# A change to a kernel

A Trainium2 kernel in raw Bass. Each change is traced through the code before it is run; then its result is given, and at the end why.

## The inputs

From the reference program:

~~~python
D_MODEL = 1024
BATCH = 1
SEQ = 512
DEPTH = 1
CHUNK = 64
SGU_BLOCK = 128
D_A = 1024
A_GROUPS = 8
A_GROUP_DIM = D_A // A_GROUPS
D_B = 1024
POOL_WINDOWS = (2, 4, 8, 16)
B_GROUPS = len(POOL_WINDOWS)
B_GROUP_DIM = D_B // B_GROUPS
D_C = 1024
CONV_WIDTH = 3
N_BRANCH = 3
SPLIT_SIZES = (D_A, D_A, D_A, D_B, D_B, D_C, D_C, D_C, D_C, N_BRANCH * D_MODEL)
N_IN = sum(SPLIT_SIZES)
SPLIT_OFFSETS = tuple(int(o) for o in np.cumsum(SPLIT_SIZES)[:-1])
RMS_EPS = 1e-6
LN_EPS = 1e-5
DEPTH_2 = 2
N_EVEN = (DEPTH_2 + 1) // 2
N_ODD = DEPTH_2 // 2
EPS = 1e-6
W_A = 1024
S5_GROUP = 16
S5_GROUPS = W_A // S5_GROUP
S5_STATE = 64
S5_DT_MIN = 1e-3
S5_DT_MAX = 1e-1
W_B = 1024
CONV_K = 31
EV_INNER = W_A + W_B
EV_IN = 2 * W_A + 3 * W_B
GLA_HEADS = 4
GLA_DV = 2048
GLA_DK = GLA_DV // 2
GLA_HK = GLA_DK // GLA_HEADS
GLA_HV = GLA_DV // GLA_HEADS
GLA_LOWRANK = 16
GLA_TAU = 16.0
GLA_CHUNK = 64
OD_IN = 2 * GLA_DK + 2 * GLA_DV + GLA_LOWRANK
_drawn_inputs = setup_inputs
def setup_inputs(seed=0):
    out = dict(first_inputs(seed))
    for name, value in second_inputs(seed + 1).items():
        if name != "x":
            out[name + "_2"] = value
    return out
def setup_inputs(seed=0):
    import zlib
    import numpy as np
    out = dict(_drawn_inputs(seed))
    spreads = {}
    factors = {'sgu_ln_g': 4.017,
     'sgu_ln_b': 8.0,
     'sgu_b': 3.22,
     'pool_b': 8.0,
     'conv_b': 8.0,
     's5_lambda_re_2': 200.0,
     's5_b_glu_2': 8.0,
     'conv_ln_b_2': 3.204,
     's5_lambda_im_2': 28.376,
     's5_log_dt_2': 30.528,
     's5_b_re_2': 38.88,
     's5_b_im_2': 39.656,
     's5_c_re_2': 39.024,
     's5_c_im_2': 38.84}
    for name, (base, spread) in spreads.items():
        noise = np.random.default_rng([zlib.crc32(name.encode()), seed]).standard_normal(out[name].shape)
        drawn = base * np.exp(spread * noise) if base else spread * noise
        out[name] = __import__('jax').numpy.asarray(drawn.astype(out[name].dtype))
    for name, factor in factors.items():
        out[name] = (out[name] * factor).astype(out[name].dtype)
    return out
~~~

## The kernel

This version passes the check below. Parts that the changes do not touch are left out, as marked.

~~~python
from contextlib import ExitStack
import numpy as np
import concourse.bass as bass
from concourse import mybir
F32 = mybir.dt.float32
F32R = mybir.dt.float32r
U32 = mybir.dt.uint32
ALU = mybir.AluOpType
ACT = mybir.ActivationFunctionType
P = 128
SEQ = 512
D = 1024
KT = D // P
TT = SEQ // P
NC = 512
RING = 4
SGU_GROUPS = 8
CHUNK = 64
POOL_WINDOWS = (2, 4, 8, 16)
PPAD = 16
CONV_K = 31
# ... lines 22 to 31 left out
HEADS = 4
HK = 256
HV = 512
LOWRANK = 16
GLA_TAU = 16.0
GCH = SEQ // CHUNK
# ... lines 38 to 48 left out
def _add(name, chunks=0, side=0, a=0, d=0, lo=None):
# ... lines 50 to 122 left out
def dve_after(name, k=0):
    i = NAMES.index(name)
    return _sum(4, i) + (k if k else JOBS[i][4])
# ... lines 126 to 147 stand in the diff
class Order:
    def __init__(self, eng, sem):
        self.eng, self.sem, self.n, self.base = eng, sem, 0, 0
    def inc(self, instruction):
        instruction.then_inc(self.sem, 1)
        self.n += 1
        return self.n
    def wait(self, n=None):
        self.eng.wait_ge(self.sem, self.base + (self.n if n is None else n))
def three_branch_s5_gla_kernel(nc, a, out):
    ctx = ExitStack()
    with ctx:
        def sem(name):
            return ctx.enter_context(nc.semaphore(name))
        at = {}
# ... lines 163 to 173 left out
        def put(name, where, shape, dt=F32, skip=0):
            return nc.alloc_sbuf_tensor_at(name, [P, *shape], dt, offset=at[where] + skip, align_bytes=4)
        WR = put("WR", "WR", [RING, 2, NC])
        WH = put("WH", "WH", [RING, 2, NC], F32R)
        WL = put("WL", "WL", [RING, 2, NC], F32R)
        HH = put("HH", "HH", [KT, SEQ], F32R)
        HL = put("HL", "HL", [KT, SEQ], F32R)
        YH = put("YH", "YH", [KT, SEQ], F32R)
        YL = put("YL", "YL", [KT, SEQ], F32R)
        ident = put("ident", "ident", [P])
        PRM = put("PRM", "PRM", [8 * N_VEC])
        TMP = put("TMP", "TMP", [2, NC])
        XN0 = put("XN0", "R1", [TT, D])
        V = put("V", "R1", [TT, D])
        CH = put("CH", "R1", [KT, PPAD + SEQ])
        U = put("U", "R2", [KT, SEQ])
        X = put("X", "R3", [TT, D])
        WIN = put("WIN", "R3", [3, PPAD + SEQ])
# ... lines 192 to 218 left out
        STAT = put("STAT", "SMALL", [4, 4], skip=272)
        BNA = put("BNA", "SMALL", [4, 2], skip=336)
# ... lines 221 to 243 left out
        SEG2 = put("SEG2", "R5", [2, PAIRS, SEG], skip=2048)
        FIX = put("FIX", "R5", [2, FB, SEG - 1, SEG_CH - 1])
        PROW0 = put("PROW0", "R6", [D], skip=4096)
        S = put("S", "YH", [2, PAIRS, NCH])
        YT = put("YT", "HH", [T4, D])
        YO = put("YO", "R2", [TT, D])
        YO2 = put("YO2", "R2", [TT, D])
        QK = put("QK", "R1", [4, SEQ])
        BC = put("BC", "R1", [2, SEQ], skip=8192)
        ET = put("ET", "R1", [2, SEQ], skip=12288)
        LWR = put("LWR", "R4", [KT, LOWRANK], skip=8192)
        LWH = put("LWH", "R4", [KT, P], F32R)
# ... lines 256 to 262 stand in the diff
        RR = put("RR", "R5", [4, SEQ], skip=8192)
        ATS = put("ATS", "R6", [TT, P])
        CMASK = put("CMASK", "R6", [P], skip=2048)
        SMASK = put("SMASK", "R6", [2 * SEQ], skip=2560)
# ... lines 267 to 276 stand in the diff
        d_wt = nc.dram_tensor("d_wt", [P, 2, PAIRS, P], F32, kind="Internal").ap()
        d_g = nc.dram_tensor("d_g", [P, 2, PAIRS, P], F32, kind="Internal").ap()
        d_tm = nc.dram_tensor("d_tm", [P, PAIRS, P], F32, kind="Internal").ap()
        d_x1 = nc.dram_tensor("d_x1", [SEQ, D], F32, kind="Internal").ap()
        w_loaded = [sem(f"w_loaded{i}") for i in range(RING)]
        w_hi, w_lo, weights_used = sem("w_hi"), sem("w_lo"), sem("weights_used")
        banks_act, banks_dve, side_done = sem("banks_act"), sem("banks_dve"), sem("side_done")
        act_seq, dve_seq, pool_seq = sem("act_seq"), sem("dve_seq"), sem("pool_seq")
        h_hi, h_lo, y_hi, y_lo = sem("h_hi"), sem("h_lo"), sem("y_hi"), sem("y_lo")
        x_in, prm_in, lam_in, c_in, b_in, sg_in, ln_in, d_in, bs_in = (sem(n) for n in (
            "x_in_unused", "prm_in", "lam_in", "c_in", "b_in", "sg_in", "ln_in", "d_in", "bs_in"))
        pw_in, x_again, frow_in, wt_in, vt_in, t6_in, x1_out, x1_in, prow0_in = (sem(n) for n in (
            "pw_in", "x_again", "frow_in", "wt_in", "vt_in", "t6_in", "x1_out", "x1_in", "prow0_in"))
        s5_out, zeros_out = sem("s5_out"), sem("zeros_out")
        x_in = [sem(f"x_in{t}") for t in range(TT)]
        zeroed = sem("zeroed")
        consts = sem("consts")
        sq0, std0, xn0 = sem("sq0"), sem("std0"), sem("xn0")
        v_std, v_done = sem("v_std"), sem("v_done")
        m_acc, sq_used, ke_done = sem("m_acc"), sem("sq_used"), sem("ke_done")
        lam_exp, lam_ang, lam_sin, lam_den, lam_rec = (sem(n) for n in (
            "lam_exp", "lam_ang", "lam_sin", "lam_den", "lam_rec"))
        pool_g, pool_w, pool_t = sem("pool_g"), sem("pool_w"), sem("pool_t")
        pool_rep = sem("pool_rep")
        sgw_masked = sem("sgw_masked")
        tmp_free = sem("tmp_free")
        ya_ready, d_ready, yb_ready, pads = sem("ya_ready"), sem("d_ready"), sem("yb_ready"), sem("pads")
        cpads = sem("cpads")
        x1_done, xn1, sq1, std1, sq2, std2 = (sem(n) for n in (
            "x1_done", "xn1", "sq1", "std1", "sq2", "std2"))
        states, conv_done = sem("states"), sem("conv_done")
        carried, states_fixed = sem("carried"), sem("states_fixed")
# ... lines 309 to 320 stand in the diff
        def col(name, kt, n=1):
            c = 8 * VEC[name] + kt
            return PRM[:, c:c + n]
        def tokens(dram):
            return dram.rearrange("(t p) d -> p t d", p=P)
        def correction(b, ri, q, slot):
            seg = S[:, :, FB * b:FB * b + FB, :].rearrange("p r g (s j) -> p r g s j", j=SEG_CH)
            shape = [P, FB, SEG - 1, SEG_CH - 1]
            return (FIX[:, slot], seg[:, ri, :, 1:SEG, 0:SEG_CH - 1],
                    TAB[:, q, FB * b:FB * b + FB, 0:SEG_CH - 1].unsqueeze(2).to_broadcast(shape),
                    seg[:, ri ^ q, :, 0:SEG - 1, SEG_CH - 1:SEG_CH].to_broadcast(shape),
# ... lines 332 to 336 left out
        def _(sp):
# ... lines 338 to 340 left out
            rows = [("pool_b", 1), ("pool_scale", 1), ("conv_w", 3), ("conv_b", 1), ("norm_pre_2", 2), ("s5_b_glu_2", 1),
                    ("conv_b_2", 1), ("conv_ln_g_2", 1), ("conv_ln_b_2", 1), ("conv_b_pw_2", 1)]
            r0 = 8
            for name, n in rows:
                src = a[name][0] if name == "conv_w" else a[name]
# ... lines 346 to 351 left out
            def halves_out(dst, src, which):
                for g in range(2):
                    half = slice(64 * g, 64 * g + 64)
                    sp.dma_start(dst[half, :, half], src(half)).then_inc(which, 16)
            def chunk(n, src, first=False):
                slot = n % RING
# ... lines 358 to 360 left out
            def c_tables():
                for i, name in enumerate(("s5_c_re_2", "s5_c_im_2")):
                    src = a[name][0].rearrange("(t r g) p n -> r g p t n", r=8, g=2)
# ... lines 364 to 366 left out
            def unit(name, src, col0):
                for q in range(4):
                    chunk(chunks_before(name) + q, src[q * 2 * P:(q + 1) * 2 * P, col0:col0 + NC])
            def section(name, src, col0, rows=D):
                n0 = chunks_before(name + ".0")
                per = rows // (2 * P)
# ... lines 373 to 379 left out
                with sp.Fori(0, 2) as u:
                    for q in range(per):
                        slot = q % RING
# ... lines 383 to 389 left out
            for m in (d_wt[:, 0], d_wt[:, 1], d_g[:, 0], d_g[:, 1], d_tm):
                for g in range(2):
                    rows, cols = slice(64 * g, 64 * g + 64), slice(64 - 64 * g, P - 64 * g)
# ... lines 393 to 450 left out
            sp.wait_ge(weights_used, used_after("b_z2.1"))
# ... lines 452 to 456 left out
            sp.dma_start(X1[:, :, :], tokens(d_x1)).then_inc(x1_in, 16)
            sp.wait_ge(tmp_free, 32)
            sp.dma_start(PROW0[:, :], a["norm_post_2"][0:1, :].broadcast_to([P, D])).then_inc(prow0_in, 16)
# ... lines 460 to 487 stand in the diff
            sp.wait_ge(fin_out, 16)
        @block.gpsimd
        def _(pool):
            seq = Order(pool, pool_seq)
            pool.memset(TMP[:, :, :], 0.0).then_inc(zeroed, 1)
            for i, name in enumerate(("s5_b_re_2", "s5_b_im_2")):
                pool.dma_start(BRAW[:, i, :, :], a[name][0].rearrange("(r g) n q -> (g n) r q", g=2)).then_inc(b_in, 16)
            seq.inc(pool.memset(ident[:, :], 0.0))
# ... lines 496 to 680 left out
            pool.wait_ge(x2_done, 4)
            seq.inc(pool.memset(CMASK[:, :], 1.0))
            seq.inc(pool.memset(ATS[:, :, :], 0.0))
# ... lines 684 to 686 left out
            seq.inc(pool.affine_select(out=CMASK[:, :], in_=CMASK[:, :], compare_op=ALU.is_ge, fill=0.0, base=0,
                                       pattern=[[1, P]], channel_multiplier=-1))
            seq.inc(pool.memset(SMASK[:, :].rearrange("p (c t) -> p c t", t=CHUNK)[:, :, 0:1], 0.0))
# ... lines 690 to 696 stand in the diff
            state = {"unit": 0, "hi": 0, "y": 0}
            lam = LS
            act.dma_start(lam[:, 0, :], a["s5_lambda_re_2"][0].rearrange("(r g) n -> (g n) r", g=2)).then_inc(lam_in, 16)
# ... lines 700 to 703 left out
            def split(units=1):
                for _u in range(units):
                    if state["unit"] >= len(UNITS):
                        return
                    name = UNITS[state["unit"]]
                    for n in range(chunks_before(name), used_after(name)):
                        act.wait_ge(w_loaded[n % RING], 16 * (n // RING + 1))
                        if n >= RING:
                            act.wait_ge(weights_used, n - RING + 1)
                        act.activation(WH[:, n % RING, :, :], WR[:, n % RING, :, :], ACT.Copy).then_inc(w_hi, 1)
# ... lines 714 to 772 left out
            act.activation(GNI[:, :, 0, :], bank("c_t", 1).rearrange("p (r q) -> p r q", q=S5_GROUP), ACT.Copy,
                           scale=-1.0).then_inc(banks_act, 1)
# ... lines 775 to 938 left out
            for u in range(2):
                if u:
                    split()
                for m in range(4):
                    kt = 4 * u + m
                    act.wait_ge(banks_dve, dve_after(f"pw.{u}", m + 1))
                    act.activation(HH[:, kt, :], BZ[:, kt, :], ACT.Copy).then_inc(h_hi, 1)
# ... lines 946 to 949 left out
            rms(lambda t: X1[:, t, :], TT, lambda t: XN2[:, t, :], lambda t: act.wait_ge(x2_done, t + 1), sq4, std4)
# ... lines 951 to 953 left out
            act.dma_start(LWR[:, :, :], a["od_w_in_2"][0][:, 6 * D:6 * D + LOWRANK].rearrange("(k p) n -> p k n", p=P)).then_inc(lw_in, 16)
            act.wait_ge(lw_in, 16)
# ... lines 956 to 987 stand in the diff
                for m in range(2):
                    seq.wait(m + 3)
                    act.activation(ET[:, m, :], ET[:, m, :], ACT.Ln, bias=1.0).then_inc(e_abs, 1)
                act.wait_ge(g_scan, h * 2 + 1)
                act.activation(ET[:, :, :], BC[:, :, :], ACT.Exp, scale=1.0 / GLA_TAU).then_inc(e_q, 1)
                act.activation(DEC[:, :, :], BC[:, :, :].rearrange("p k (c t) -> p k c t", t=CHUNK)[:, :, :, CHUNK - 1],
                               ACT.Exp, scale=1.0 / GLA_TAU).then_inc(dec_in, 1)
                act.wait_ge(qd_done, h + 1)
# ... lines 996 to 1023 stand in the diff
            seq = Order(dve, dve_seq)
            state = {"unit": 0, "via": 0}
            def split(units=1):
                for _u in range(units):
                    if state["unit"] >= len(UNITS):
                        return
                    name = UNITS[state["unit"]]
                    for n in range(chunks_before(name), used_after(name)):
                        s = n % RING
                        dve.wait_ge(w_hi, n + 1)
                        dve.tensor_tensor(WL[:, s, :, :], WR[:, s, :, :], WH[:, s, :, :].bitcast(F32),
                                          ALU.subtract).then_inc(w_lo, 1)
                    state["unit"] += 1
            def done(job):
                dve.wait_ge(weights_used if job in UNITS else side_done,
# ... lines 1039 to 1142 left out
            def windows(k):
                w = POOL_WINDOWS[k]
                for kt in (2 * k, 2 * k + 1):
                    dve.wait_ge(banks_act, act_after(f"b_p.{kt // 4}", kt % 4 + 1))
                    src, step = CH[:, kt, :], 1
                    slot = 0
                    while step < w:
                        seq.inc(dve.tensor_tensor(WIN[:, slot, PPAD:], src[:, PPAD:], src[:, PPAD - step:PPAD - step + SEQ], ALU.add))
                        src, slot, step = WIN[:, slot, :], slot ^ 1, 2 * step
# ... lines 1152 to 1277 left out
            def convolve(n):
                for kt, k, s in todo[conv["i"]:conv["i"] + n]:
# ... lines 1280 to 1284 left out
                    else:
                        seq.wait(conv[s])
                        last = k == CONV_K - 1
# ... lines 1288 to 1325 left out
            for i in range(2):
                for m in range(4):
                    kt = 4 * i + m
                    dve.wait_ge(y_hi, 24 + kt + 1)
                    src = bank(f"y_t.{i}", m).rearrange("p (t c) -> p t c", t=T4)
# ... lines 1331 to 1387 left out
            for t in range(TT):
                seq.inc(dve.scalar_tensor_tensor(YO[:, t, :], YO[:, t, :], STAT[:, 3, t:t + 1], PROW0[:, :], ALU.mult, ALU.mult))
            for t in range(TT):
                seq.wait(seq.n - TT + 1 + t)
                dve.tensor_tensor(X1[:, t, :], X1[:, t, :], YO[:, t, :], ALU.add).then_inc(x2_done, 1)
            dve.wait_ge(std4, 1)
            rstd(1)
            for t in range(TT):
                dve.tensor_scalar(XN2[:, t, :], X1[:, t, :], STAT[:, 3, t:t + 1], None, ALU.mult).then_inc(xn2, 1)
            dve.memset(LWH[:, :, :].bitcast(F32), 0.0).then_inc(lw_zero, 1)
            dve.memset(LWL[:, :, :].bitcast(F32), 0.0).then_inc(lw_zero, 1)
            turned("u2_t.0", 0, "norm_pre1", 5)
# ... lines 1400 to 1478 stand in the diff
            dve.wait_ge(prow1_in, 16)
            for t in range(TT):
                seq.inc(dve.scalar_tensor_tensor(YO2[:, t, :], YO2[:, t, :], STAT[:, 3, t:t + 1], PROW1[:, :], ALU.mult, ALU.mult))
            for t in range(TT):
                seq.wait(seq.n - TT + 1 + t)
                dve.tensor_tensor(YO2[:, t, :], X1[:, t, :], YO2[:, t, :], ALU.add).then_inc(fin, 1)
        @block.tensor
        def _(pe):
            state = {"n": 0}
            def free(name, skip=True):
# ... lines 1489 to 1493 left out
                    pe.wait_ge(banks_act, _sum(3, i - 1))
                if _sum(4, i - 1):
                    pe.wait_ge(banks_dve, _sum(4, i - 1))
# ... lines 1497 to 1510 stand in the diff
                                    st, mv = tok(x, m), w[:, s, kk, :]
                                else:
                                    st, mv = w[:, s, kk, m * P:(m + 1) * P], x
                                mm = pe.matmul(out_banks[m], st, mv, start=(kt == 0 and i == 0), stop=(kt == 2 * per - 1 and i == 2))
                    mm.then_inc(weights_used, 1)
# ... lines 1516 to 1523 left out
            H, Y = acts_of(HH, HL), acts_of(YH, YL)
            def section(name, acts, r, rows=False, tok=tile, per=4, units=(0, 1)):
                for u in units:
                    job = f"{name}.{u}"
                    free(job)
                    unit(chunks_before(job), [bank(job, m) for m in range(4)], acts, r if u == 0 else (lambda kt: None),
                         rows, tok, per=per)
            def run(names, acts, r):
# ... lines 1532 to 1534 left out
                n0 = chunks_before(names[0] + ".0")
# ... lines 1536 to 1577 left out
            for i in range(4):
                free(f"w_t.{i}")
                for r in range(8):
                    for m in range(4):
                        ri, g = m // 2, m % 2
                        half = slice(64 * g, 64 * g + 64)
# ... lines 1584 to 1595 left out
            for i in range(2):
                free(f"k.{i}")
                for r in range(8):
                    for m in range(4):
                        oc, g = 2 * i + m // 2, m % 2
                        pr, half = 8 * oc + r, slice(64 * g, 64 * g + 64)
# ... lines 1602 to 1697 left out
            section("ev_a", H, ready(h_lo, 3), rows=True, units=(1,))
            section("pw", Y, ready(y_lo, 4))
            section("ev_b", H, ready(h_lo, 4), rows=True)
# ... lines 1701 to 1703 left out
            pe.wait_ge(lw_lo, 1)
            pe.wait_ge(h_lo, 48)
            for kt in range(KT):
# ... lines 1707 to 1782 stand in the diff
    from concourse import mybir as _mybir
    from concourse.bass_utils import run_bass_kernel_spmd as _run
# ... lines 1785 to 1790 left out
    out = nc.dram_tensor("out_0_dram", (1, SEQ, D), _mybir.dt.float32, kind="ExternalOutput").ap()
# ... lines 1792 to 1794 left out
~~~

## The check

Each version is built for the chip and then run in the instruction-level simulator with its race detector on. The run must end, and the outputs must be finite and agree with the reference within bounds. A version can fail by a data race, a semaphore race, a deadlock, NaN or inf, wrong values, a read of memory that it has not written, or a refusal by the build. The simulator fills memory that was never written with NaN and refuses most reads of bytes that still belong to an earlier tile.

## Change 1, to the kernel above

~~~diff
--- before.py
+++ after.py
@@ -126,22 +126,16 @@
 UNITS = [j[0] for j in JOBS if j[1]]
 N_STATIC = _sum(1, len(JOBS))
 HEAD_CHUNKS = 16
-HDVE, HACT, HST, HD0, HS0 = 18, 14, 13, 5, 1
-HSEQ_ACT, HSEQ_DVE = 4, 1
-HS_D, HS_I = {0: HS0 + 4}, {}
-_n = HS0 + 4
-for _c in range(GCH):
-    if _c + 1 < GCH - 1:
-        _n += 1
-        HS_D[_c + 1] = _n
-    if _c:
-        _n += 1
-        HS_I[_c] = _n
-HS_O = [HS_I[2 * _t + 1] for _t in range(TT)]
-HS_OT = [_n + _m + 1 for _m in range(4)]
-HSIDE = _n + 4 - HS0
-def st_after(c):
-    return 1 + 2 * c
+V_AT, R_AT, QK_AT = 0, 4, 8
+HST = 5
+HSEQ_ACT, HSEQ_DVE = 4, 12
+def out_at(last):
+    return QK_AT if last else QK_AT + 4
+def head_base(h):
+    return h * HEAD_CHUNKS + (N_STATIC + 4)
+def loaded(h, at, last=False):
+    before = 16 * (N_STATIC // RING) + 32
+    return h * 80 + before + {V_AT: 16, R_AT: 32, QK_AT: 48 if last else 64, QK_AT + 4: 80}[at]
 W_IN = {n: i * D for i, n in enumerate(
     ["a_u", "a_v", "a_z", "b_p", "b_z", "c_h", "c_b", "c_c", "c_z", "g0", "g1", "g2"])}
 EV_IN = {n: i * D for i, n in enumerate(["a_in", "a_z2", "b_val", "b_gate", "b_z2"])}
@@ -256,7 +250,7 @@
         LWL = put("LWL", "R4", [KT, P], F32R, skip=4096)
         QD = put("QD", "R4", [2, SEQ])
         KE = put("KE", "R4", [2, SEQ], skip=4096)
-        KDC = put("KDC", "R4", [2, SEQ], skip=8192)
+        KD1 = put("KD1", "R4", [2, TT, CHUNK], skip=8192)
         KTK = put("KTK", "R4", [TT, 2, P], skip=12288)
         PROW1 = put("PROW1", "R4", [D])
         V2 = put("V2", "R5", [TT, HV])
@@ -267,10 +261,13 @@
         GU = put("GU", "R6", [HK], skip=6656)
         LR = put("LR", "TMP", [SEQ])
         DEC = put("DEC", "TMP", [2, GCH], skip=2048)
+        DD = put("DD", "TMP", [2, TT], skip=2112)
         OH = put("OH", "YH", [4, SEQ], F32R)
         OL = put("OL", "YH", [4, SEQ], F32R, skip=8192)
         ST = put("ST", "YL", [2, 2, HV])
         ON = put("ON", "YL", [TT, HV], skip=8192)
+        KX = put("KX", "YL", [2, SEQ], skip=8192)
+        QX = put("QX", "YL", [2, SEQ], skip=12288)
         PS = ctx.enter_context(nc.psum_tensor("PS", [P, 8, NC], F32))
         def bank(name, m):
             return PS[:, 4 * (NAMES.index(name) % 2) + m, :]
@@ -309,12 +306,17 @@
         ya_final, z_cent, z_sq, z_norm, z_act, ones_in = (sem(n) for n in (
             "ya_final", "z_cent", "z_sq", "z_norm", "z_act", "ones_in"))
         sq3, std3, x2_done, sq4, std4, xn2 = (sem(n) for n in ("sq3", "std3", "x2_done", "sq4", "std4", "xn2"))
-        lw_in, lw_zero, lw_hi, lw_lo, gla_consts, y2_zero = (sem(n) for n in (
-            "lw_in", "lw_zero", "lw_hi", "lw_lo", "gla_consts", "y2_zero"))
+        lw_in, lw_zero, lw_hi, lw_lo, gla_consts = (sem(n) for n in (
+            "lw_in", "lw_zero", "lw_hi", "lw_lo", "gla_consts"))
         gu_in = sem("gu_in")
-        e_abs, g_scan, e_q, e_ke, e_d, dec_in, qd_done, kd_done = (sem(n) for n in (
-            "e_abs", "g_scan", "e_q", "e_ke", "e_d", "dec_in", "qd_done", "kd_done"))
-        hd_side, hd_act, hd_dve = sem("hd_side"), sem("hd_act"), sem("hd_dve")
+        e_abs, g_scan, e_q, e_ke, e_d, dec_in, qd_done, kx_done, qx_done = (sem(n) for n in (
+            "e_abs", "g_scan", "e_q", "e_ke", "e_d", "dec_in", "qd_done", "kx_done", "qx_done"))
+        lr_out, g_out, kt_out, sc_out, d_out, o_out, ot_out = (sem(n) for n in (
+            "lr_out", "g_out", "kt_out", "sc_out", "d_out", "o_out", "ot_out"))
+        qk_copied, v_copied, r_copied, kt_copied = (sem(n) for n in (
+            "qk_copied", "v_copied", "r_copied", "kt_copied"))
+        g_read, ats_copied, on_done, y2_add = (sem(n) for n in (
+            "g_read", "ats_copied", "on_done", "y2_add"))
         o_sq, o_std, o_f, o_hi, o_lo, rr_in, st_done = (sem(n) for n in (
             "o_sq", "o_std", "o_f", "o_hi", "o_lo", "rr_in", "st_done"))
         sq5, std5, fin, fin_out, prow1_in = sem("sq5"), sem("std5"), sem("fin"), sem("fin_out"), sem("prow1_in")
@@ -460,28 +462,40 @@
             section("pw", a["conv_w_pw_2"][0], 0)
             section("ev_b", ev_out[D:2 * D, :], 0)
             od_in, od_out = a["od_w_in_2"][0], a["od_w_out_2"][0]
-            with sp.Fori(0, HEADS) as h:
-                def head_chunk(j, pieces):
-                    slot = j % RING
-                    sp.wait_ge(w_lo, h * HEAD_CHUNKS + (N_STATIC + j - RING + 1))
-                    for c0, width, src in pieces:
-                        sp.dma_start(WR[:, slot, :, c0:c0 + width],
-                                     src.rearrange("(k p) n -> p k n", p=P)).then_inc(w_loaded[slot], 16)
+            def head_chunk(n, j, pieces):
+                sp.wait_ge(w_lo, n + (j - RING + 1))
+                for c0, width, src in pieces:
+                    sp.dma_start(WR[:, j % RING, :, c0:c0 + width],
+                                 src.rearrange("(k p) n -> p k n", p=P)).then_inc(w_loaded[j % RING], 16)
+            def in_rows(q, col, width):
+                return od_in[q * 2 * P:(q + 1) * 2 * P, bass.ds(col, width)]
+            def qk_in(n, h):
                 for q in range(4):
-                    rows = od_in[q * 2 * P:(q + 1) * 2 * P, :]
-                    head_chunk(q, [(0, HK, rows[:, bass.ds(h * HK, HK)]),
-                                   (HK, HK, rows[:, bass.ds(h * HK + HEADS * HK, HK)])])
+                    head_chunk(n, q, [(0, HK, in_rows(q, h * HK, HK)), (HK, HK, in_rows(q, h * HK + HEADS * HK, HK))])
+            def gu_rows(h):
+                sp.dma_start(GU[0:LOWRANK, :], a["gla_w_gate_up_2"][0][:, bass.ds(h * HK, HK)]).then_inc(gu_in, 16)
+                sp.dma_start(GU[LOWRANK:LOWRANK + 1, :], a["gla_b_gate_2"][0:1, bass.ds(h * HK, HK)]).then_inc(gu_in, 16)
+            qk_in(N_STATIC, 0)
+            sp.wait_ge(x2_done, 4)
+            gu_rows(0)
+            def head(h, last):
+                n = head_base(h)
                 for q in range(4):
-                    rows = od_in[q * 2 * P:(q + 1) * 2 * P, :]
-                    head_chunk(4 + q, [(0, HV, rows[:, bass.ds(h * HV + 2 * HEADS * HK, HV)])])
+                    head_chunk(n, V_AT + q, [(0, HV, in_rows(q, h * HV + 2 * HEADS * HK, HV))])
                 for q in range(4):
-                    rows = od_in[q * 2 * P:(q + 1) * 2 * P, :]
-                    head_chunk(8 + q, [(0, HV, rows[:, bass.ds(h * HV + 2 * HEADS * HK + HEADS * HV, HV)])])
+                    head_chunk(n, R_AT + q, [(0, HV, in_rows(q, h * HV + (2 * HEADS * HK + HEADS * HV), HV))])
+                if not last:
+                    sp.wait_ge(g_out, h + 1)
+                    gu_rows(h + 1)
+                    qk_in(n + QK_AT, h + 1)
                 for u in range(2):
                     for q in range(2):
-                        head_chunk(12 + 2 * u + q,
+                        head_chunk(n, out_at(last) + 2 * u + q,
                                    [(0, NC, od_out[bass.ds(h * HV + q * 2 * P, 2 * P), u * NC:(u + 1) * NC])])
-            sp.wait_ge(hd_side, HS0 + HEADS * HSIDE)
+            with sp.Fori(0, HEADS - 1) as h:
+                head(h, False)
+            head(HEADS - 1, True)
+            sp.wait_ge(ot_out, 4 * HEADS)
             sp.dma_start(PROW1[:, :], a["norm_post_2"][1:2, :].broadcast_to([P, D])).then_inc(prow1_in, 16)
             sp.wait_ge(fin, 4)
             sp.dma_start(tokens(out[0]), YO2[:, :, :]).then_inc(fin_out, 16)
@@ -690,7 +704,7 @@
             seq.wait()
             pool.memset(CMASK[0:CHUNK, CHUNK:P], 0.0).then_inc(gla_consts, 1)
             pool.wait_ge(xn2, 4)
-            pool.memset(YO2[:, :, :], 0.0).then_inc(y2_zero, 1)
+            pool.memset(YO2[:, :, :], 0.0).then_inc(y2_add, 8)
         @block.scalar
         def _(act):
             seq = Order(act, act_seq)
@@ -956,32 +970,28 @@
             act.wait_ge(lw_zero, 2)
             act.activation(LWH[:, :, 0:LOWRANK], LWR[:, :, :], ACT.Copy).then_inc(lw_hi, 1)
             act.wait_ge(gla_consts, 1)
-            act.wait_ge(hd_side, HS0)
+            act.wait_ge(lr_out, 1)
             act.activation(LR[0:LOWRANK, :], bank("lr", 0)[0:LOWRANK, :], ACT.Copy).then_inc(banks_act, 1)
-            with act.Fori(0, HEADS) as h:
-                def hsplit(j0, n):
-                    for j in range(j0, j0 + n):
-                        slot = j % RING
-                        act.wait_ge(w_loaded[slot], h * 80 + (16 * (N_STATIC // RING) + 32 + 16 * (j // RING)))
-                        act.wait_ge(weights_used, h * HEAD_CHUNKS + (N_STATIC + j - RING + 1))
-                        act.activation(WH[:, slot, :, :], WR[:, slot, :, :], ACT.Copy).then_inc(w_hi, 1)
-                def used(j):
-                    return h * HEAD_CHUNKS + (N_STATIC + j)
-                def aside(k):
-                    return h * HSIDE + k
+            A, B = [PS[:, m, :] for m in range(4)], [PS[:, 4 + m, :] for m in range(4)]
+            def hsplit(n, j0, count, value):
+                for j in range(j0, j0 + count):
+                    act.wait_ge(w_loaded[j % RING], value)
+                    act.wait_ge(weights_used, n + (j - RING + 1))
+                    act.activation(WH[:, j % RING, :, :], WR[:, j % RING, :, :], ACT.Copy).then_inc(w_hi, 1)
+            def qk_out(n, banks):
+                act.wait_ge(weights_used, n)
+                for m in range(4):
+                    act.activation(QK[:, m, :], banks[m], ACT.Copy).then_inc(qk_copied, 1)
+            hsplit(N_STATIC, 0, 4, 16 * (N_STATIC // RING) + 32)
+            qk_out(N_STATIC + 4, A)
+            junk = [KE[:, 0, :], KE[:, 1, :], QD[:, 0, :], QD[:, 1, :]]
+            def head(h, last):
+                n = head_base(h)
                 seq.base, seq.n = h * HSEQ_ACT, 0
-                act.wait_ge(hd_side, h * HSIDE + HS0)
-                act.dma_start(GU[0:LOWRANK, :], a["gla_w_gate_up_2"][0][:, bass.ds(h * HK, HK)]).then_inc(gu_in, 16)
-                act.dma_start(GU[LOWRANK:LOWRANK + 1, :], a["gla_b_gate_2"][0:1, bass.ds(h * HK, HK)]).then_inc(gu_in, 16)
-                hsplit(0, 4)
-                hsplit(4, 4)
-                act.wait_ge(weights_used, used(4))
-                act.wait_ge(hd_dve, h * HDVE + HD0)
-                for m in range(4):
-                    act.activation(QK[:, m, :], PS[:, m, :], ACT.Copy).then_inc(hd_act, 1)
-                act.wait_ge(hd_side, aside(HS0 + 1))
+                hsplit(n, V_AT, 4, loaded(h, V_AT))
+                act.wait_ge(g_out, h + 1)
                 for m in range(2):
-                    seq.inc(act.activation(ET[:, m, :], PS[:, 4 + m, :], ACT.Abs))
+                    seq.inc(act.activation(ET[:, m, :], B[m], ACT.Abs))
                 for m in range(2):
                     seq.wait(m + 1)
                     seq.inc(act.activation(ET[:, m, :], ET[:, m, :], ACT.Exp, scale=-1.0))
@@ -996,28 +1006,36 @@
                 act.activation(ET[:, :, :], BC[:, :, :], ACT.Exp, scale=-1.0 / GLA_TAU).then_inc(e_ke, 1)
                 act.wait_ge(g_scan, h * 2 + 2)
                 act.wait_ge(ke_done, h + 1)
-                act.activation(ET[:, :, :], KDC[:, :, :], ACT.Exp, scale=1.0 / GLA_TAU).then_inc(e_d, 1)
-                hsplit(8, 4)
-                act.wait_ge(weights_used, used(8))
-                for m in range(4):
-                    act.activation(V2[:, m, :], PS[:, m, :], ACT.Copy).then_inc(hd_act, 1)
-                hsplit(12, 4)
-                act.wait_ge(weights_used, used(12))
-                for m in range(4):
-                    act.activation(RR[:, m, :], PS[:, 4 + m, :], ACT.Silu).then_inc(hd_act, 1)
-                act.wait_ge(hd_side, aside(HS0 + 2))
+                act.activation(ET[:, :, :], KX[:, :, :], ACT.Exp, scale=1.0 / GLA_TAU).then_inc(e_d, 1)
+                hsplit(n, R_AT, 4, loaded(h, R_AT))
+                act.wait_ge(weights_used, n + 4)
+                for m in range(4):
+                    act.activation(V2[:, m, :], A[m], ACT.Copy).then_inc(v_copied, 1)
+                hsplit(n, QK_AT, 4, loaded(h, QK_AT, last))
+                act.wait_ge(weights_used, n + 8)
+                for m in range(4):
+                    act.activation(RR[:, m, :], B[m], ACT.Silu).then_inc(r_copied, 1)
+                act.wait_ge(kt_out, h + 1)
                 for m in range(2):
                     act.activation(KTK[:, 2 * m:2 * m + 2, :, :].rearrange("p t k n -> p (t k n)"),
-                                   PS[:, m, :], ACT.Copy).then_inc(hd_act, 1)
-                for m in range(4):
-                    act.wait_ge(hd_side, aside(HS_O[m]))
-                    act.activation(ON[:, m, :], PS[:, m, :], ACT.Square, accum_out=STAT[:, 0, m:m + 1]).then_inc(o_sq, 1)
+                                   A[m], ACT.Copy).then_inc(kt_copied, 1)
+                for m in range(4):
+                    act.wait_ge(o_out, h * 4 + (m + 1))
+                    act.activation(junk[m], A[m], ACT.Square, accum_out=STAT[:, 0, m:m + 1]).then_inc(o_sq, 1)
                 act.wait_ge(o_sq, h * 4 + 4)
                 act.activation(STAT[:, 1, :], STAT[:, 0, :], ACT.Sqrt, scale=1.0 / HV, bias=EPS[:, 0:1]).then_inc(o_std, 1)
-                for m in range(4):
-                    act.wait_ge(o_f, h * 4 + m + 1)
+                if not last:
+                    hsplit(n, out_at(last), 2, loaded(h, out_at(last)))
+                for m in range(4):
+                    act.wait_ge(o_f, h * 4 + (m + 1))
                     act.activation(OH[:, m, :], RR[:, m, :], ACT.Copy).then_inc(o_hi, 1)
-            act.wait_ge(hd_dve, HD0 + HEADS * HDVE)
+                if not last:
+                    qk_out(n + 12, B)
+                    hsplit(n, out_at(last) + 2, 2, loaded(h, out_at(last)))
+            with act.Fori(0, HEADS - 1) as h:
+                head(h, False)
+            head(HEADS - 1, True)
+            act.wait_ge(y2_add, 8 * (HEADS + 1))
             rms(lambda t: YO2[:, t, :], TT, lambda t: XN2[:, t, :], lambda t: None, sq5, std5)
         @block.vector
         def _(dve):
@@ -1400,79 +1418,112 @@
             turned("u2_t.1", 4, "norm_pre1", 5)
             dve.wait_ge(lw_hi, 1)
             dve.tensor_tensor(LWL[:, :, 0:LOWRANK], LWR[:, :, :], LWH[:, :, 0:LOWRANK].bitcast(F32), ALU.subtract).then_inc(lw_lo, 1)
-            dve.memset(BNA[:, 0, 0:1], 0.0).then_inc(hd_dve, HD0)
             dve.wait_ge(gla_consts, 1)
+            A, B = [PS[:, m, :] for m in range(4)], [PS[:, 4 + m, :] for m in range(4)]
+            def hsplit(n, j0, count):
+                for j in range(j0, j0 + count):
+                    s = j % RING
+                    dve.wait_ge(w_hi, n + (j + 1))
+                    dve.tensor_tensor(WL[:, s, :, :], WR[:, s, :, :], WH[:, s, :, :].bitcast(F32),
+                                      ALU.subtract).then_inc(w_lo, 1)
+            hsplit(N_STATIC, 0, 4)
+            hsplit(head_base(0), V_AT, 2)
             seq0 = seq.n
-            with dve.Fori(0, HEADS) as h:
+            def chunks4(v):
+                return v.rearrange("p k (t c i) -> p k t c i", c=2, i=CHUNK)
+            def head(h, last):
+                n = head_base(h)
                 seq.base, seq.n = h * HSEQ_DVE + seq0, 0
-                def hsplit(j0, n):
-                    for j in range(j0, j0 + n):
-                        s = j % RING
-                        dve.wait_ge(w_hi, h * HEAD_CHUNKS + (N_STATIC + j + 1))
-                        dve.tensor_tensor(WL[:, s, :, :], WR[:, s, :, :], WH[:, s, :, :].bitcast(F32),
-                                          ALU.subtract).then_inc(w_lo, 1)
-                def ev(k):
-                    return h * HDVE + (HD0 + k)
-                hsplit(0, 4)
-                hsplit(4, 4)
+                hsplit(n, V_AT + 2, 2)
                 for m in range(2):
                     dve.wait_ge(e_abs, h * 2 + (m + 1))
-                    dve.scalar_tensor_tensor(ET[:, m, :], PS[:, 4 + m, :], 0.0, ET[:, m, :], ALU.min, ALU.subtract).then_inc(hd_dve, 1)
-                dve.wait_ge(hd_dve, ev(2))
+                    dve.scalar_tensor_tensor(ET[:, m, :], B[m], 0.0, ET[:, m, :], ALU.min, ALU.subtract).then_inc(g_read, 1)
+                dve.wait_ge(g_read, h * 2 + 2)
                 dve.tensor_tensor_scan(BC[:, :, :].rearrange("p k t -> p (k t)"), SMASK[:, :],
                                        ET[:, :, :].rearrange("p k t -> p (k t)"), 0.0, ALU.mult, ALU.add).then_inc(g_scan, 1)
                 dve.wait_ge(e_q, h + 1)
-                dve.wait_ge(hd_act, h * HACT + 4)
+                dve.wait_ge(qk_copied, h * 4 + 4)
                 dve.scalar_tensor_tensor(QD[:, :, :], QK[:, 0:2, :], float(HK) ** -0.5, ET[:, :, :], ALU.mult, ALU.mult).then_inc(qd_done, 1)
                 dve.wait_ge(e_ke, h + 1)
                 dve.tensor_tensor(KE[:, :, :], QK[:, 2:4, :], ET[:, :, :], ALU.mult).then_inc(ke_done, 1)
                 dve.wait_ge(g_scan, h * 2 + 1)
                 b4 = BC[:, :, :].rearrange("p k (c t) -> p (k c) t", t=CHUNK)
-                dve.tensor_tensor(KDC[:, :, :].rearrange("p k (c t) -> p (k c) t", t=CHUNK),
+                dve.tensor_tensor(KX[:, :, :].rearrange("p k (c t) -> p (k c) t", t=CHUNK),
                                   b4[:, :, CHUNK - 1:CHUNK].to_broadcast([P, 2 * GCH, CHUNK]), b4, ALU.subtract).then_inc(g_scan, 1)
+                dve.wait_ge(dec_in, h + 1)
+                dec = DEC[:, :, :].rearrange("p k (t c) -> p k t c", c=2)
+                seq.inc(dve.tensor_tensor(DD[:, :, :], dec[:, :, :, 0], dec[:, :, :, 1], ALU.mult))
+                dve.wait_ge(qd_done, h + 1)
+                for k in range(2):
+                    qd, qx = [v[:, k, :].rearrange("p (t c i) -> p t c i", c=2, i=CHUNK) for v in (QD, QX)]
+                    seq.inc(dve.tensor_copy(qx[:, :, 0, :], qd[:, :, 0, :]))
+                    seq.inc(dve.tensor_tensor(qx[:, :, 1, :], qd[:, :, 1, :],
+                                              dec[:, k, :, 0:1].to_broadcast([P, TT, CHUNK]), ALU.mult))
+                seq.wait(5)
+                dve.memset(BNA[:, 0, 0:1], 0.0).then_inc(qx_done, 1)
                 dve.wait_ge(e_d, h + 1)
-                dve.tensor_tensor(KDC[:, :, :], QK[:, 2:4, :], ET[:, :, :], ALU.mult).then_inc(kd_done, 1)
-                hsplit(8, 4)
-                hsplit(12, 4)
-                for m in range(4):
-                    dve.wait_ge(hd_act, h * HACT + (8 + m + 1))
+                for k in range(2):
+                    kr, et, kx = [v.rearrange("p (t c i) -> p t c i", c=2, i=CHUNK) for v in (QK[:, 2 + k, :], ET[:, k, :], KX[:, k, :])]
+                    seq.inc(dve.tensor_tensor(KD1[:, k, :, :], kr[:, :, 0, :], et[:, :, 0, :], ALU.mult))
+                    seq.inc(dve.tensor_tensor(kx[:, :, 1, :], kr[:, :, 1, :], et[:, :, 1, :], ALU.mult))
+                for k in range(2):
+                    seq.wait(6 + 2 * k)
+                    kx = KX[:, k, :].rearrange("p (t c i) -> p t c i", c=2, i=CHUNK)
+                    seq.inc(dve.tensor_tensor(kx[:, :, 0, :], KD1[:, k, :, :],
+                                              dec[:, k, :, 1:2].to_broadcast([P, TT, CHUNK]), ALU.mult))
+                seq.wait(11)
+                dve.memset(BNA[:, 0, 1:2], 0.0).then_inc(kx_done, 1)
+                hsplit(n, R_AT, 4)
+                hsplit(n, QK_AT, 4)
+                for m in range(4):
+                    dve.wait_ge(r_copied, h * 4 + (m + 1))
                     if m == 3:
-                        dve.wait_ge(hd_side, h * HSIDE + (HS0 + 3))
+                        dve.wait_ge(sc_out, h + 1)
                     dve.tensor_scalar(RR[:, m, :], RR[:, m, :], col("gla_norm_g", m), None, ALU.mult).then_inc(rr_in, 1)
                 for t in range(TT):
-                    dve.copy_predicated(ATS[:, t, :], CMASK[:, :].bitcast(U32), PS[:, 4, t * P:(t + 1) * P]).then_inc(hd_dve, 1)
-                for c in range(GCH - 1):
-                    dve.wait_ge(hd_side, h * HSIDE + HS_D[c])
-                    if c >= 2:
-                        dve.wait_ge(hd_side, h * HSIDE + HS_I[c - 1])
-                    delta = PS[:, 4 + 2 * (c % 2):6 + 2 * (c % 2), :]
-                    if c == 0:
+                    dve.copy_predicated(ATS[:, t, :], CMASK[:, :].bitcast(U32), A[2][:, t * P:(t + 1) * P]).then_inc(ats_copied, 1)
+                dve.tensor_copy(ATS[0:CHUNK, :, CHUNK:P],
+                                A[3][0:CHUNK, 0:TT * CHUNK].rearrange("p (t i) -> p t i", i=CHUNK)).then_inc(ats_copied, 1)
+                for t in range(TT - 1):
+                    dve.wait_ge(d_out, h * 3 + (t + 1))
+                    delta = PS[:, 4 + 2 * (t % 2):6 + 2 * (t % 2), :]
+                    if t == 0:
                         dve.tensor_copy(ST[:, 0, :, :], delta).then_inc(st_done, 1)
-                        dve.wait_ge(dec_in, h + 1)
                         continue
-                    dve.wait_ge(st_done, h * HST + st_after(c - 1))
+                    dve.wait_ge(st_done, h * HST + (2 * t - 1))
+                    if t == 2:
+                        dve.wait_ge(o_out, h * 4 + 2)
                     for k in range(2):
-                        dve.scalar_tensor_tensor(ST[:, c % 2, k, :], ST[:, (c - 1) % 2, k, :], DEC[:, k, c:c + 1], delta[:, k, :],
+                        dve.scalar_tensor_tensor(ST[:, t % 2, k, :], ST[:, (t - 1) % 2, k, :], DD[:, k, t:t + 1], delta[:, k, :],
                                                  ALU.mult, ALU.add).then_inc(st_done, 1)
                 dve.wait_ge(o_std, h + 1)
                 seq.inc(dve.reciprocal(STAT[:, 3, :], STAT[:, 1, :]))
                 seq.wait()
                 for m in range(TT):
-                    dve.tensor_scalar(ON[:, m, :], PS[:, m, :], STAT[:, 3, m:m + 1], None, ALU.mult).then_inc(hd_dve, 1)
+                    dve.tensor_scalar(ON[:, m, :], A[m], STAT[:, 3, m:m + 1], None, ALU.mult).then_inc(on_done, 1)
+                if not last:
+                    hsplit(n, out_at(last), 2)
                 dve.wait_ge(rr_in, h * 4 + 4)
                 for m in range(4):
-                    dve.wait_ge(hd_side, h * HSIDE + HS_OT[m])
-                    dve.tensor_tensor(RR[:, m, :], PS[:, 4 + m, :], RR[:, m, :], ALU.mult).then_inc(o_f, 1)
+                    dve.wait_ge(ot_out, h * 4 + (m + 1))
+                    dve.tensor_tensor(RR[:, m, :], A[m], RR[:, m, :], ALU.mult).then_inc(o_f, 1)
                 for m in range(4):
                     dve.wait_ge(o_hi, h * 4 + (m + 1))
                     dve.tensor_tensor(OL[:, m, :], RR[:, m, :], OH[:, m, :].bitcast(F32), ALU.subtract).then_inc(o_lo, 1)
-                dve.wait_ge(y2_zero, 1)
+                if not last:
+                    hsplit(n, out_at(last) + 2, 2)
+                dve.wait_ge(y2_add, h * 8 + 8)
                 for u in range(2):
-                    dve.wait_ge(weights_used, h * HEAD_CHUNKS + (N_STATIC + 12 + 2 * (u + 1)))
+                    if u and not last:
+                        hsplit(n, HEAD_CHUNKS + V_AT, 2)
+                    dve.wait_ge(weights_used, n + (out_at(last) + 2 * (u + 1)))
                     for t in range(TT):
-                        dve.tensor_tensor(YO2[:, t, u * NC:(u + 1) * NC], PS[:, 4 * u + t, :], YO2[:, t, u * NC:(u + 1) * NC],
-                                          ALU.add).then_inc(hd_dve, 1)
+                        dve.tensor_tensor(YO2[:, t, u * NC:(u + 1) * NC], (B, A)[u][t], YO2[:, t, u * NC:(u + 1) * NC],
+                                          ALU.add).then_inc(y2_add, 1)
                 assert seq.n == HSEQ_DVE
+            with dve.Fori(0, HEADS - 1) as h:
+                head(h, False)
+            head(HEADS - 1, True)
             seq.base, seq.n = 0, seq0 + HEADS * HSEQ_DVE
             dve.wait_ge(std5, 1)
             rstd(1)
@@ -1497,14 +1548,16 @@
                 if prev[5]:
                     pe.wait_ge(h_lo if prev[5][0] == "h" else y_lo, prev[5][1])
             halves = ((0, 0), (0, 1), (1, 0))
-            def unit(n0, out_banks, acts, kt_ready, rows, tok=None, slot0=0, per=4):
-                for q in range(per):
+            def unit(n0, out_banks, acts, kt_ready, rows, tok=None, slot0=0, per=4, chunks=None, bank_ready=None):
+                for q in chunks or range(per):
                     s = (slot0 + q) % RING
                     pe.wait_ge(w_lo, n0 + (q + 1))
                     for kk in range(2):
                         kt = 2 * q + kk
                         kt_ready(kt)
                         for m in range(4):
+                            if bank_ready and kt == 0:
+                                bank_ready(m)
                             for i, (wi, ai) in enumerate(halves):
                                 w, x = (WH, WL)[wi], acts(kt)[ai]
                                 if rows:
@@ -1707,76 +1760,81 @@
                 for i, (wi, ai) in enumerate(halves):
                     mm = pe.matmul(bank("lr", 0), (LWH, LWL)[wi][:, kt, :], (HH, HL)[ai][:, kt, :],
                                    start=(kt == 0 and i == 0), stop=(kt == KT - 1 and i == 2))
-            mm.then_inc(hd_side, HS0)
+            mm.then_inc(lr_out, 1)
             pe.wait_ge(banks_act, act_after("lr"))
-            with pe.Fori(0, HEADS) as h:
-                A, B = [PS[:, m, :] for m in range(4)], [PS[:, 4 + m, :] for m in range(4)]
-                nowait = lambda kt: None
-                def chunk0(j):
-                    return h * HEAD_CHUNKS + (N_STATIC + j)
-                def evd(k):
-                    return h * HDVE + (HD0 + k)
-                def eva(k):
-                    return h * HACT + k
-                pe.wait_ge(hd_dve, evd(-4))
-                unit(chunk0(0), A, H, nowait, False)
-                pe.wait_ge(hd_dve, evd(0))
+            A, B = [PS[:, m, :] for m in range(4)], [PS[:, 4 + m, :] for m in range(4)]
+            nowait = lambda kt: None
+            unit(N_STATIC, A, H, nowait, False)
+            def head(h, last):
+                n = head_base(h)
                 pe.wait_ge(gu_in, h * 32 + 32)
+                pe.wait_ge(y2_add, h * 8 + 4)
                 for m in range(2):
                     mm = pe.matmul(B[m], GU[0:LOWRANK + 1, m * P:(m + 1) * P], LR[0:LOWRANK + 1, :], start=True, stop=True)
-                mm.then_inc(hd_side, 1)
-                pe.wait_ge(hd_act, eva(4))
-                unit(chunk0(4), A, H, nowait, True, tile)
-                pe.wait_ge(hd_dve, evd(2))
-                unit(chunk0(8), B, H, nowait, False)
-                pe.wait_ge(hd_act, eva(8))
-                pe.wait_ge(kd_done, h + 1)
+                mm.then_inc(g_out, 1)
+                pe.wait_ge(qk_copied, h * 4 + 4)
+                unit(n + V_AT, A, H, nowait, True, tile, bank_ready=lambda m: pe.wait_ge(y2_add, h * 8 + (4 + m + 1)))
+                pe.wait_ge(g_read, h * 2 + 2)
+                unit(n + R_AT, B, H, nowait, False)
+                pe.wait_ge(v_copied, h * 4 + 4)
+                pe.wait_ge(kx_done, h + 1)
                 for t in range(TT):
                     for k in range(2):
                         mm = pe.transpose(A[t // 2][:, ((t % 2) * 2 + k) * P:((t % 2) * 2 + k + 1) * P],
-                                          KDC[:, k, t * P:(t + 1) * P], ident[:, :])
-                mm.then_inc(hd_side, 1)
-                pe.wait_ge(hd_act, eva(12))
-                pe.wait_ge(ke_done, h + 1)
+                                          KX[:, k, t * P:(t + 1) * P], ident[:, :])
+                mm.then_inc(kt_out, 1)
                 for t in range(TT):
                     for k in range(2):
-                        mm = pe.matmul(B[0][:, t * P:(t + 1) * P], KE[:, k, t * P:(t + 1) * P], QD[:, k, t * P:(t + 1) * P],
-                                       start=(k == 0), stop=(k == 1))
-                mm.then_inc(hd_side, 1)
-                pe.wait_ge(hd_act, eva(14))
-                pe.wait_ge(hd_dve, evd(6))
-                def delta(c):
-                    if c >= 2:
-                        pe.wait_ge(st_done, h * HST + st_after(c - 2))
-                    half = slice(64 * (c % 2), 64 * (c % 2) + 64)
+                        pe.matmul(A[2][:, t * P:(t + 1) * P], KE[:, k, t * P:(t + 1) * P], QD[:, k, t * P:(t + 1) * P],
+                                  start=(k == 0), stop=(k == 1))
+                for t in range(TT):
                     for k in range(2):
-                        mm = pe.matmul(B[2 * (c % 2) + k], KTK[half, c // 2, k, :], V2[half, c // 2, :], start=True, stop=True)
-                    mm.then_inc(hd_side, 1)
+                        mm = pe.matmul(A[3][0:CHUNK, t * CHUNK:(t + 1) * CHUNK], KD1[:, k, t, :],
+                                       QD[:, k, t * P + CHUNK:(t + 1) * P], start=(k == 0), stop=(k == 1))
+                mm.then_inc(sc_out, 1)
+                def delta(t):
+                    for k in range(2):
+                        mm = pe.matmul(B[2 * (t % 2) + k], KTK[:, t, k, :], V2[:, t, :], start=True, stop=True)
+                    mm.then_inc(d_out, 1)
+                pe.wait_ge(r_copied, h * 4 + 4)
+                pe.wait_ge(kt_copied, h * 2 + 2)
                 delta(0)
-                for c in range(GCH):
-                    t, half = c // 2, slice(64 * (c % 2), 64 * (c % 2) + 64)
-                    if c % 2 == 0:
-                        pe.matmul(A[t], ATS[:, t, :], V2[:, t, :], start=True, stop=False, skip_group_check=True)
-                    if c + 1 < GCH - 1:
-                        delta(c + 1)
-                    if c:
-                        pe.wait_ge(st_done, h * HST + st_after(c - 1))
-                        for k in range(2):
-                            mm = pe.matmul(A[t][half, :], QD[:, k, c * CHUNK:(c + 1) * CHUNK], ST[:, (c - 1) % 2, k, :],
-                                           start=False, stop=(k == 1), skip_group_check=True)
-                        mm.then_inc(hd_side, 1)
-                pe.wait_ge(st_done, h * HST + HST)
+                delta(1)
+                pe.wait_ge(ats_copied, h * 5 + 5)
+                for t in range(TT):
+                    mm = pe.matmul(A[t], ATS[:, t, :], V2[:, t, :], start=True, stop=(t == 0), skip_group_check=True)
+                    if t == 0:
+                        mm.then_inc(o_out, 1)
+                pe.wait_ge(st_done, h * HST + 1)
+                delta(2)
+                pe.wait_ge(qx_done, h + 1)
+                for t in range(1, TT):
+                    pe.wait_ge(st_done, h * HST + (2 * t - 1))
+                    for k in range(2):
+                        mm = pe.matmul(A[t], QX[:, k, t * P:(t + 1) * P], ST[:, (t - 1) % 2, k, :],
+                                       start=False, stop=(k == 1), skip_group_check=True)
+                    mm.then_inc(o_out, 1)
+                if not last:
+                    pe.wait_ge(st_done, h * HST + HST)
+                    unit(n + QK_AT, B, H, nowait, False, chunks=(0, 1))
+                pe.wait_ge(on_done, h * 4 + 4)
                 for m in range(4):
                     for t in range(TT):
-                        if m == 0:
-                            pe.wait_ge(hd_dve, evd(6 + t + 1))
-                        mm = pe.transpose(B[m][:, t * P:(t + 1) * P], ON[:, t, m * P:(m + 1) * P], ident[:, :])
-                    mm.then_inc(hd_side, 1)
+                        mm = pe.transpose(A[m][:, t * P:(t + 1) * P], ON[:, t, m * P:(m + 1) * P], ident[:, :])
+                    mm.then_inc(ot_out, 1)
+                if not last:
+                    unit(n + QK_AT, B, H, nowait, False, chunks=(2, 3))
                 O = acts_of(OH, OL)
                 o_ready = lambda kt: pe.wait_ge(o_lo, h * 4 + (kt + 1))
-                unit(chunk0(12), A, O, o_ready, True, tile, slot0=0, per=2)
+                free_b = None if last else lambda m: pe.wait_ge(qk_copied, h * 4 + (4 + m + 1))
+                if last:
+                    pe.wait_ge(st_done, h * HST + HST)
+                unit(n + out_at(last), B, O, o_ready, True, tile, slot0=0, per=2, bank_ready=free_b)
                 pe.wait_ge(o_f, h * 4 + 4)
-                unit(chunk0(14), B, O, nowait, True, tile, slot0=2, per=2)
+                unit(n + (out_at(last) + 2), A, O, nowait, True, tile, slot0=2, per=2)
+            with pe.Fori(0, HEADS - 1) as h:
+                head(h, False)
+            head(HEADS - 1, True)
 def kernel(**inputs):
     import numpy as _np
     import concourse.bacc as _bacc
~~~

### Trace

1. Hunks in order.
- Constants: `V_AT, R_AT, QK_AT = 0, 4, 8`, `HST = 5`, `HSEQ_DVE = 12`, `head_base`, `loaded`.
- Buffers: KDC becomes KD1 (R4+8192); DD (TMP+2112), KX (YL+8192) and QX (YL+12288) are new.
- Semaphores: the hd_* counters are split into one per event; `y2_add` replaces `y2_zero`.
- SP: QK chunks load one head ahead, GU rows move here, and the last head is peeled.
- Pool: the YO2 memset increments `y2_add` by 8.
- ACT: splits reordered, Square output goes to `junk` in KE/QD, `qk_out` copies banks A, then B.
- DVE: QX, KD1 and KX are built, the state steps per 128 tokens, ATS gains a cross block, YO2 reads B, then A.
- PE: `unit` gains `chunks` and `bank_ready`; the head is reordered.

2. Placement. DEC takes 2*8*4 = 64 bytes, ending at 2112; DD takes 32, ending at 2144 of TMP's 4096, beyond LR's 2048. KD1 takes 2048 from 8192, below KTK at 12288. ST is 8192 bytes, KX 8192..12287, QX 12288..16383; both share bytes with ON. Is ON written while QX is read? ON waits on `o_std`, after `o_sq`, after all four `o_out`, after the QX matmuls. The next KX write follows the DVE's wait `ot_out, h*4+4`, so the ON transposes are finished. Closed.

3. Arithmetic. SMASK restarts the sum every 64 tokens. In a pair with decays d0 and d1, the second query half carries d0 (QX), the first key half carries d1 (`kx[:, :, 0, :]` = KD1*dec[1]), and the state carries DD = d0*d1. The cross score is KD1·QD, exp(b_i + end0 - b_j), with no d1. A[3] rows 0..63 hold keys and 256 columns; they go to `ATS[0:CHUNK, :, CHUNK:P]`, the block CMASK zeroes. The result is the same function.

4. Chunk counts. Head 0: n = N+4, V n..n+3, R n+4..7, next QK n+8..11, out n+12..15. Head 3 puts out at n+8..11. The total is N+4+48+12 = N+64. Each normal head adds 16+16+32+16 = 80 to a `w_loaded`, so V +16, R +32, QK +64, out +80; the last out is +48. All agree with `loaded`.

5. Could the reordered splits deadlock? Before the loop the DVE splits QK0 and two V chunks. ACT splits QK0, waits `weights_used` N+4 (PE's unit has all four), then splits V. SP loads V once `w_lo` reaches N+1 onward. Inside the head, R splits need `weights_used` n+4 from the V unit, which needs V splits, `qk_copied` and `y2_add`. QK splits need n+8, and PE's R unit needs DVE's R splits after `kx_done`. The `kx_done` chain is e_q, qd_done, e_ke, ke_done, e_d, each with its producer issued ahead. SP's QK loads wait on `g_out`, which needs only GU and bank B. Closed.

6. End of a normal head. ACT's out chunks 12 and 13 need `weights_used` n+9, n+10, given by `chunks=(0, 1)`, issued before PE waits on `on_done`. Chunks 14 and 15 need n+11, n+12, given by `chunks=(2, 3)`. DVE's `hsplit(n, HEAD_CHUNKS + V_AT, 2)` needs ACT's next-head V splits, which need n+13, n+14, the u=0 unit; ACT has by then finished its current head. SP's loads for them need `w_lo` n+13, n+14, already reached. Head 2 does this for head 3. No cycle.

7. `y2_add`. Pool brings it to 8; DVE waits `h*8+8` before its own adds, so the two writers are ordered. After head 0's u=0 it is 12, equal to PE's `h*8+4` at h=1, freeing B. The values 13..16 free A[0..3] through `bank_ready`. ACT's final wait is 40 = 8+32. At h=0 the removed `hd_dve` wait also guarded `turned` reads; PE's wait `w_lo` N+1 comes from a DVE split issued after them.

8. Other banks. QK for the next head enters B after `st_done` reaches h*5+5, so every delta is read; Silu's reads were closed by `r_copied`. Output u=0 enters B[m] after `qk_copied` h*4+5+m; at h=0 the counter goes from 4 to 8, matching. Output u=1 enters A after `o_f` 4. Transposes fill A[0], A[1] after `v_copied`; score banks are 2 and 3 while ACT reads 0 and 1. The output matmuls wait on `kt_copied` and all five `ats_copied`. The transposes after them wait on four `on_done`.

9. State. `st_done` runs 1, then 3, then 5; PE waits 1, 3, 5. delta(2) reuses B[0:2] after value 1, the copy of delta(0). ST[0] is rewritten at t=2 after `o_out` h*4+2, the t=1 reader. ST[1] is read at t=2 and written at t=1. For t≥1, A[t] opens with `start=True` and accumulates in its own bank. Per the Trainium skill's PSUM page, only that bank's bits are cleared, so the groups stay separate.

10. `seq` on DVE: DD 1, QX 2..5, products 6..9, scaled 10 and 11, reciprocal 12. `seq.wait(6+2*k)` covers KD1[k]; `seq.wait(11)` precedes the `kx_done` memset. PE no longer waits on `ke_done`: ACT does, before `e_d`, and DVE waits on `e_d` before `kx_done`, so KE is complete. QD and QX are likewise covered.

11. `junk`: Square m=0 overwrites KE after `o_out` h*4+1, following the score matmuls in PE order. QD is overwritten at m=2, after `qx_done` and PE's QD reads. PROW1 lands on QD only after the 16th `ot_out`, past all Squares.

12. GU shares R6 with PROW0 (4096..8191). SP waits on `x2_done` 4, after PROW0's last read; later rows wait on `g_out`. `gu_in` rises 32 per head.

13. ATS: four `copy_predicated` then one `tensor_copy` into part of the same bytes, with no wait. Does the pair race? Both are DVE instructions, and the mask leaves the cross block untouched. The VectorE page says the queue is strict FIFO and that the following op does not start until the pipe empties; its warning concerns a read after a write, while this is write after write. Neither instruction reads the other's output, and PE waits for all five. The value is right; how the detector treats the pair is the residual risk.

14. Legality: A[3] is one PSUM input with a 4-byte dtype, all its partitions start at 0, and Pool touches no PSUM. Matmul outputs stay within a bank. `head(3)` uses plain integers, and (h+1) peaks at 3, inside the weight's width.

15. Weighing: counts, bank handovers and overlays all close. The riskiest new access is the ATS cross-block copy over the predicated writes, closed by same-engine order and by `pe.wait_ge(ats_copied, h * 5 + 5)`. The expectation is a pass, with a reported race as the main alternative.

Verdict before the run: it passes the check (chance of passing: 76 in 100).

### Result

The version failed with a data race.

~~~text
RaceCondition: Single-core race (core 0)
WRITE(ATS_140) without proper synchronization with prior op WRITE(ATS_140) which is DVE instruction #986, but this WRITE is only synchronized with DVE instructions through #976.
Prior Instruction I-5248 : DVE CopyPredicated out=[dt.float32@ATS_140_set+128:[[512, 128], [1, 128]]] in=[dt.uint32@CMASK_141_set:[[128, 128], [1, 128]], dt.float32@PS_set+1152:[[4096, 128], [1, 128]]]  update:S[ats_copied]++1
Current Instruction I-5251 : DVE TensorCopy out=[dt.float32@ATS_140_set+64:[[512, 64], [128, 4], [1, 64]]] in=[dt.float32@PS_set+1536:[[4096, 64], [1, 256]]]  update:S[ats_copied]++1
~~~

## Trying a fix

Step 13 names the pair: the prior `CopyPredicated` on `ATS`, #986, and the current `TensorCopy`, I-5251, at offset +64, ordered only through #976. Its same-engine argument fails, and a masked write still covers those bytes. The copy needs a wait on the four increments of `ats_copied` before it.

~~~diff
--- before.py
+++ after.py
@@ -1483,4 +1483,5 @@
                 for t in range(TT):
                     dve.copy_predicated(ATS[:, t, :], CMASK[:, :].bitcast(U32), A[2][:, t * P:(t + 1) * P]).then_inc(ats_copied, 1)
+                dve.wait_ge(ats_copied, h * 5 + 4)
                 dve.tensor_copy(ATS[0:CHUNK, :, CHUNK:P],
                                 A[3][0:CHUNK, 0:TT * CHUNK].rearrange("p (t i) -> p t i", i=CHUNK)).then_inc(ats_copied, 1)
~~~

Each head adds four increments of `ats_copied` before the copy and one with it, so `h * 5 + 4` orders all four predicated writes first. The fifth comes after the wait, and PE still waits for `h * 5 + 5`. All awaited writes are already issued, so no cycle arises, and no buffer or count changes. The risk is a later fault that this report hid, since the run stopped before most of the head had executed. Chance of passing: 85 in 100.

The patched version passed the check.

The run confirms that the added wait removes the reported race; the patched version was not run on a chip. It cures the missing order: the copy waits for four completions. It gives up any overlap of the copy with the fourth predicated write. The printed lines show no other place to mend. The forecast's "before most of the head had executed" is false: 37 of a normal head's 70 DVE instructions precede the copy.

## Why change 1 failed

The deciding rule comes from the message: for the detector, queue order on DVE does not order two writes whose access patterns overlap, whatever the mask. Before the change, the four predicated writes went to disjoint `t` blocks, with no second writer in the head. Harm on a chip is not settled: the PSUM page gives VectorE a strict FIFO, the VectorE page lets an instruction that is not held start earlier, and its measured stale cases are reads after writes.

The trace in hindsight. Step 13 found the pair "with no wait" and closed it with "the following op does not start until the pipe empties". The VectorE page qualifies that sentence: an instruction that is not held starts earlier. Both instructions read PSUM and write SBUF from start quadrant 0, so by the held model the copy behind the last predicated write is not held, and no completion order follows. The step also credited the strict FIFO to the VectorE page; the PSUM page states it, and it gives queue order only.

The step let the mask remove the overlap, although `ATS[:, t, :]` names the whole block. It left the detector as a residual risk, and step 15 called the place closed. PE's wait for five increments orders the reader, not the fourth writer before the fifth.

The needed form stood nearby: `seq.wait(5)` and `seq.wait(11)` order DVE behind DVE. The patched version passed with that one wait, so steps 5 and 6, on deadlock, held in the run.

To carry over. When a change adds a second write on the same engine to bytes that an earlier write's access pattern covers, look for a wait or an explicit drain that orders it behind that write's completion. TensorE's PSUM writes from one row tile, which land in issue order, are another case. A mask that skips the elements, FIFO order, or a wait at the later reader did not count for the checker here.
